# A change to a kernel

A Trainium2 kernel in Tile. Each change is traced through the code before it is run; then its result is given, and at the end why.

## The inputs

From the reference program:

~~~python
D_MODEL = 1024
BATCH = 1
SEQ = 512
DEPTH = 1
DEC_BATCH = 8
DEC_SEQ = 4
PAST_LEN = 4096
PAGE_SIZE = 128
SSD_INNER = D_MODEL
SSD_HEAD_DIM = 64
SSD_HEADS = SSD_INNER // SSD_HEAD_DIM
SSD_GROUPS = 2
SSD_STATE = 64
SSD_CONV = 4
SSD_CONV_CH = SSD_INNER + 2 * SSD_GROUPS * SSD_STATE
MLSTM_INNER = D_MODEL
MLSTM_HEADS = 4
MLSTM_HEAD_DIM = MLSTM_INNER // MLSTM_HEADS
CHUNK = 128
D_FF = ((8 * D_MODEL // 3 + 255) // 256) * 256
FFN_CONV = 3
IN_SPLITS = (SSD_INNER, SSD_CONV_CH, SSD_HEADS, MLSTM_INNER, MLSTM_INNER, MLSTM_INNER,
             2 * MLSTM_HEADS, MLSTM_INNER, 2 * D_MODEL)
N_IN = SSD_INNER + SSD_CONV_CH + SSD_HEADS + 4 * MLSTM_INNER + 2 * MLSTM_HEADS + 2 * D_MODEL
ALPHA = (2 * DEPTH) ** 0.25
BETA = (8 * DEPTH) ** -0.25
EPS = 1e-5
kernel_name = "hybrid_ssd_mlstm_convffn_step"
_first_inputs = setup_inputs
_narrow_inputs = setup_inputs
~~~

The reference program's inputs, by name, type and shape:

~~~text
x_prompt: float32 [1, 512, 1024]
x_sample: float32 [8, 4, 1024]
state_ssd: float32 [1, 8, 16, 64, 64]
state_ssd_conv: float32 [1, 8, 3, 1280]
state_mlstm_c: float32 [1, 8, 4, 256, 256]
state_mlstm_n: float32 [1, 8, 4, 256]
state_mlstm_m: float32 [1, 8, 4]
state_ffn_conv: float32 [1, 8, 2, 5632]
w_in: float32 [1, 1024, 8472]
ssd_conv_w: float32 [1, 4, 1280]
ssd_conv_b: float32 [1, 1280]
ssd_dt_bias: float32 [1, 16]
ssd_a_log: float32 [1, 16]
ssd_d: float32 [1, 16]
ssd_norm_w: float32 [1, 1024]
mlstm_gate_b: float32 [1, 8]
mlstm_norm_w: float32 [1, 1024]
w_branch_a: float32 [1, 1024, 1024]
w_branch_b: float32 [1, 1024, 1024]
w_out: float32 [1, 1024, 1024]
ln1_g: float32 [1, 1024]
ln1_b: float32 [1, 1024]
ffn_w_up: float32 [1, 1024, 5632]
ffn_conv_w: float32 [1, 3, 5632]
ffn_conv_b: float32 [1, 5632]
ffn_w_down: float32 [1, 2816, 1024]
ln2_g: float32 [1, 1024]
ln2_b: float32 [1, 1024]
~~~

## The kernel

This version passes the check below. Parts that the changes do not touch are left out, as marked.

~~~python
from contextlib import ExitStack
import concourse.bass as bass
import concourse.tile as tile
from concourse import mybir
from concourse._compat import with_exitstack
F32 = mybir.dt.float32
F32R = mybir.dt.float32r
BF16 = mybir.dt.bfloat16
AF = mybir.ActivationFunctionType
ALU = mybir.AluOpType
PSUM = bass.MemoryType.PSUM
T = 544
TP = 512
HF = ((0, 272), (272, 544))
NB = 8
DFF = 2816
NF = DFF // 128
ALPHA = 2.0 ** 0.25
EPS = 1e-5
BIG = 2.0 ** 100
_P = {}
_n = 0
for _name, _w in (
    ("rb", 1), ("cw", 40), ("cb", 10), ("dd", 8), ("nw", 8), ("mw", 8),
    ("g1", 8), ("b1", 8), ("g2", 8), ("b2", 8), ("fw", 132), ("fb", 44),
    ("arow", 1), ("m0", 8),
):
    _P[_name] = (_n, _n + _w)
    _n += _w
NPRM = _n
_C = {}
_n = 0
for _name, _w in (
    ("ident", 128), ("tri", 128), ("tri32", 32), ("mean", 128), ("ones", 128), ("bm", 8),
    ("bmq", 256), ("sgn", 1), ("sela", 16), ("selm", 4), ("selg", 128), ("m8", 8), ("g2", 2),
    ("rg", 64),
):
    _C[_name] = (_n, _n + _w)
    _n += _w
NCON = _n
@with_exitstack
def hybrid_step(ctx: ExitStack, tc: tile.TileContext, h):
    nc = tc.nc
    V, S, G, PE = nc.vector, nc.scalar, nc.gpsimd, nc.tensor
    con = ctx.enter_context(tc.tile_pool(name="con", bufs=1))
    wp = ctx.enter_context(tc.tile_pool(name="wp", bufs=2))
    kt = ctx.enter_context(tc.tile_pool(name="kt", bufs=1))
    pmm = ctx.enter_context(tc.tile_pool(name="pmm", bufs=4, space=PSUM))
    pms = ctx.enter_context(tc.tile_pool(name="pms", bufs=4, space=PSUM))
    def xt(name, dt=F32R):
        return kt.tile([128, T], dt, tag="x", name=name, bufs=16)
    def yt(shape, name, dt=F32):
        return kt.tile(shape, dt, tag="y", name=name, bufs=32)
    def qt(shape, name, dt=F32):
        return kt.tile(shape, dt, tag="q", name=name, bufs=12)
    def mm_ps(name="mm"):
        return pmm.tile([128, 512], F32, tag="mm", name=name)
    def ps(name="ps"):
        return pms.tile([128, 512], F32, tag="ps", name=name)
    def split(hi, lo, src, scale=None):
        if scale is None:
            S.copy(hi, src)
            V.tensor_sub(lo, src, hi.bitcast(F32))
        else:
            S.activation(hi, src, AF.Copy, scale=scale)
            V.scalar_tensor_tensor(lo, src, scale, hi.bitcast(F32), ALU.mult, ALU.subtract)
    def w_tiles():
        raw = wp.tile([128, 1024], F32, tag="raw", name="wraw", bufs=3)
        wh = wp.tile([128, 1024], F32R, tag="wh", name="wh", bufs=2)
        wl = wp.tile([128, 1024], F32R, tag="wl", name="wl", bufs=2)
        return raw, wh, wl
    def load_w(src, n=1024):
        with tc.high_priority(offset=1000000):
            return load_w_(src, n)
    def load_w_(src, n):
        raw, wh, wl = w_tiles()
        nc.sync.dma_start(out=raw[:, :n], in_=src)
        split(wh[:, :n], wl[:, :n], raw[:, :n])
        return wh, wl
    def gemm_k(psl, w0, w1, x, first, last, halves=(0, 1)):
        xh, xl = x
        for p, hf in zip(psl, halves):
            a, b = HF[hf]
            PE.matmul(p[:, :272], w0, xh[:, a:b], start=first, stop=False)
            PE.matmul(p[:, :272], w0, xl[:, a:b], start=False, stop=False)
        for p, hf in zip(psl, halves):
            a, b = HF[hf]
            PE.matmul(p[:, :272], w1, xh[:, a:b], start=False, stop=last)
    def gemm(srcs, X, halves=(0, 1)):
        if not isinstance(srcs, list):
            srcs = [(srcs, 8)]
        psl = [mm_ps() for _ in halves]
        kk = 0
        for src, nk in srcs:
            wh, wl = load_w(src, nk * 128)
            for k in range(nk):
                c = slice(k * 128, k * 128 + 128)
                gemm_k(psl, wh[:, c], wl[:, c], X[kk], kk == 0, kk == len(X) - 1, halves)
                kk += 1
        return psl
    epsc = con.tile([128, 3], F32, name="epsc")
    V.memset(epsc[:, 0:1], EPS)
    V.memset(epsc[:, 1:2], -0.5)
    V.memset(epsc[:, 2:3], 4 * EPS)
    warm = yt([128, 128], "warm", BF16)
    V.memset(warm, 1.0)
    S.copy(warm[:, 0:1], epsc[:, 0:1])
    pwarm = ps("pwarm")
    for i in range(36):
        PE.matmul(pwarm[:, 0:128], warm, warm, start=True, stop=True)
    X = []
    psf = [[mm_ps(), mm_ps()] for _ in range(2)] + [[ps(), ps()] for _ in range(2)]
    prm = con.tile([128, NPRM], F32, name="prm")
    cst = con.tile([128, NCON], F32, name="cst")
    for k2 in range(4):
        raw, wh, wl = w_tiles()
        for k in (2 * k2, 2 * k2 + 1):
            c = slice((k % 2) * 512, (k % 2) * 512 + 512)
            xr = yt([128, T], "xraw")
            nc.sync.dma_start(out=xr, in_=h["xT"][k])
            nc.scalar.dma_start(out=raw[:, c], in_=h["w0"][k])
            X.append((xt("xh"), xt("xl")))
            split(X[k][0], X[k][1], xr)
            split(wh[:, c], wl[:, c], raw[:, c])
            for i in range(4):
                d = slice((k % 2) * 512 + i * 128, (k % 2) * 512 + i * 128 + 128)
                gemm_k(psf[i], wh[:, d], wl[:, d], X[k], k == 0, k == 7)
    nc.scalar.dma_start(out=prm, in_=h["prm"])
    nc.scalar.dma_start(out=cst, in_=h["cst"])
    def P(name, i=None, n=1):
        a, b = _P[name]
        return prm[:, a:b] if i is None else prm[:, a + i : a + i + n]
    def C(name):
        a, b = _C[name]
        return cst[:, a:b]
    ident = C("ident")
    sela = con.tile([64, 16], F32R, name="sela")
    V.tensor_copy(sela, C("sela")[0:64])
    selw = con.tile([64, 4], F32R, name="selw")
    V.tensor_copy(selw, C("selm")[0:64])
    selm = con.tile([64, 4], F32R, name="selm")
    V.tensor_scalar(selm, C("selm")[0:64], -1.0, None, ALU.mult)
    identb = con.tile([128, 128], BF16, name="identb")
    V.tensor_copy(identb, ident)
    mneg = con.tile([128, 4, 128], BF16, name="mneg")
    V.tensor_scalar(
        mneg, C("tri").unsqueeze(1).to_broadcast([128, 4, 128]), BIG, -BIG, ALU.mult, ALU.add
    )
    mneg32 = con.tile([128, 16, 32], BF16, name="mneg32")
    V.memset(mneg32, 0.0)
    V.tensor_scalar(
        mneg32[0:32], C("tri32")[0:32].unsqueeze(1).to_broadcast([32, 16, 32]), BIG, -BIG,
        ALU.mult, ALU.add,
    )
    w1 = h["w1"]
    OFF = dict(z=0, xs=8, q=15, k=23, v=31, o=39, ga=47, gb=55)
    mixp = ExitStack()
    big = mixp.enter_context(tc.tile_pool(name="big", bufs=1))
    work = mixp.enter_context(tc.tile_pool(name="work", bufs=1))
    def w2(shape, name, dt=F32):
        return work.tile(shape, dt, tag="w2", name=name, bufs=5)
    def w4(shape, name, dt=F32):
        return work.tile(shape, dt, tag="w4", name=name, bufs=3)
    def tiny(shape, name, dt=F32):
        return work.tile(shape, dt, tag="tiny", name=name, bufs=6)
    tm = big.tile([128, 5, 128], F32, name="tm")
    mHL = big.tile([64, T], F32R, name="mHL")
    wHL = big.tile([64, T], F32R, name="wHL")
    wcb = big.tile([128, 4, 12], F32, name="wcb")
    wse = big.tile([32, 4], F32, name="wse")
    dend = big.tile([32, 16], F32, name="dend")
    mo = big.tile([36, 9], F32, name="mo")
    smp = big.tile([128, 24, 32], F32, name="smp")
    def hl(dst, src, a):
        n = a.stop - a.start
        G.memset(dst.bitcast(F32), 0.0)
        S.copy(dst[0:n], src[a])
        (V if a.start else G).tensor_sub(dst[32 : 32 + n], src[a], dst[0:n].bitcast(F32))
    R = slice(32, 36)
    def row(n, name):
        return qt([n, T], name)
    rmask = row(36, "rmask")
    nc.scalar.dma_start(out=rmask, in_=h["rmask"])
    u = row(68, "u")
    for p, (a, b) in zip(psf[0], HF):
        V.tensor_scalar(
            u[:, a:b], p[0:68, :272], P("rb")[0:68], C("sgn")[0:68], ALU.add, ALU.mult
        )
    ea, w_, lw, z0 = (row(36, n) for n in ("ea", "w_", "lw", "z0"))
# ... lines 190 to 192 left out
    S.activation(ea, ea, AF.Exp, scale=-1.0)
    V.tensor_scalar(w_, ea, 1.0, None, ALU.add)
    S.activation(lw, w_, AF.Ln)
    V.scalar_tensor_tensor(w_, w_, -1.0, ea, ALU.add, ALU.subtract)
    V.tensor_scalar(ea, ea, -0.5, 1.0, ALU.mult, ALU.add)
    V.tensor_mul(w_, w_, ea)
    V.scalar_tensor_tensor(w_, u[0:36], 0.0, w_, ALU.max, ALU.subtract)
# ... lines 200 to 208 left out
    acs = row(16, "acs")
    V.tensor_tensor_scan(acs, rmask[0:16], dtar[0:16], 0.0, ALU.mult, ALU.add)
    ecs = row(16, "ecs")
    S.activation(ecs, acs, AF.Exp)
    V.tensor_scalar(rt[64:80], acs, -1.0, None, ALU.mult)
    aHL = qt([64, T], "aHL", F32R)
    hl(aHL, acs, slice(0, 16))
    eHL = qt([64, T], "eHL", F32R)
    hl(eHL, ecs, slice(0, 16))
    lf, bcu, gr = ea, w_, u
    V.tensor_scalar(lf[R], sp[R], -1.0, None, ALU.mult)
    V.tensor_tensor_scan(bcu[R], rmask[R], lf[R], 0.0, ALU.mult, ALU.add)
    V.tensor_copy(gr[R], u[64:68])
    V.tensor_sub(gr[R], gr[R], bcu[R])
# ... lines 223 to 227 left out
    mrow, mt, mp, wi = lw, ea, w_, z0
    V.tensor_tensor_scan(mrow[R], z0[R], gr[R], 0.0, ALU.add, ALU.max)
    hl(mHL, mrow, R)
    V.tensor_add(mt[R], bcu[R], mrow[R])
    V.tensor_scalar(mp[R, 0:128], mrow[R, 0:128], -1.0, None, ALU.mult)
    V.tensor_sub(
        mp[R, 128:512].rearrange("p (c t) -> p c t", c=3),
# ... lines 235 to 246 left out
    V.tensor_copy(mo[R, 1:9], mt[R, 515:544:4])
    nc.gpsimd.dma_start(out=h["o_m"], in_=mo[R])
    wb = tiny([36, 4, 12], "wb")
    id4 = ident[R, R].unsqueeze(2)
# ... lines 251 to 256 left out
    pw = ps("pw")
    PE.matmul(pw[:, 0:48], C("ones")[R], wb[R].rearrange("p h e -> p (h e)"), start=True, stop=True)
    V.tensor_copy(wcb, pw[:, 0:48].rearrange("p (h e) -> p h e", h=4))
    ws = tiny([128, 32], "ws")
# ... lines 261 to 287 left out
    xs = [yt([128, T], "xs") for _ in range(8)]
    def conv(j, psl):
        raw = yt([128, 571], "craw")
        G.memset(raw[:, 0:3], 0.0)
        rs_ = raw[:, 515:571].rearrange("p (b i) -> p b i", b=8)
        G.tensor_copy(rs_[:, :, 0:3], hist[:, j])
        with tc.high_priority(offset=1000000):
            S.copy(raw[:, 3:275], psl[0][:, :272])
            S.copy(raw[:, 275:515], psl[1][:, :240])
            S.copy(rs_[:, :, 3:7], psl[1][:, 240:272].rearrange("p (b i) -> p b i", b=8))
        G.tensor_copy(cvo[:, j, 0:3], raw[:, 512:515])
        G.tensor_copy(cvo[:, j, 3:27].rearrange("p (b i) -> p b i", b=8), rs_[:, :, 4:7])
# ... lines 300 to 303 left out
        for t in range(1, 3):
            V.scalar_tensor_tensor(
                acc[:, 0:568], raw[:, t : t + 568], P("cw", 4 * j + t), acc[:, 0:568],
                ALU.mult, ALU.add,
            )
        dst = bt if j == 8 else ct if j == 9 else xs[j]
        V.scalar_tensor_tensor(
            dst[:, 0:512], raw[:, 3:515], P("cw", 4 * j + 3), acc[:, 0:512], ALU.mult, ALU.add
# ... lines 312 to 325 left out
    SM = slice(512, 544)
# ... lines 327 to 393 left out
        py = ps("py")
# ... lines 395 to 440 left out
        V.tensor_copy(on, C("ones")[0:64])
# ... lines 442 to 448 left out
        PE.matmul(p3, identb, mneg32, start=False, stop=True)
# ... lines 450 to 534 left out
        py = ps("py")
# ... lines 536 to 546 left out
    def qkv_head(hd):
        out = []
        for s in range(3):
            for d in range(2):
                j = 2 * hd + d
                psl = gemm(w1[OFF["qkv"[s]] + j], X)
                t_ = qt([128, T], "qkv"[s])
                for p, (a, b) in zip(psl, HF):
                    S.copy(t_[:, a:b], p[:, :272])
                G.tensor_copy(smp[:, 8 * s + j], t_[:, SM])
                out.append(t_)
        return out[0:2], out[2:4], out[4:6]
    heads = [qkv_head(hd) for hd in range(2)]
    sq = yt([128, T], "sqsum")
    Y = []
    for j in range(8):
        psl = gemm(w1[OFF["z"] + j], X)
# ... lines 564 to 575 left out
        split(yh, yl, xs[j], scale=P("nw", j))
        Y.append((yh, yl))
    rsa = big.tile([128, T], F32, name="rsa")
# ... lines 579 to 582 left out
    S.activation(rsa, rsa, AF.Exp, scale=-0.5)
# ... lines 584 to 598 left out
    def mlstm_head(hd, q, k, v):
        pwm = ps("pwm")
        p3 = pwm.rearrange("p (c t) -> p c t", c=4)
        PE.matmul(p3, identb, mneg, start=True, stop=False)
# ... lines 603 to 609 left out
        for c in range(4):
            tk = slice(c * 128, c * 128 + 128)
            for d in range(2):
                PE.matmul(pss[:, tk], k[d][:, tk], q[d][:, tk], start=d == 0, stop=d == 1)
# ... lines 614 to 620 left out
        for z in range(2):
            pv, pk = ps("pv"), ps("pk")
            for t_, p in ((v, pv), (k, pk)):
                for c in range(2):
                    for d in range(2):
                        o = c * 256 + d * 128
                        s = (2 * z + c) * 128
                        PE.transpose(p[:, o : o + 128], t_[d][:, s : s + 128], ident)
            S.copy(v1[:, 2 * z : 2 * z + 2, 0:256], pv.rearrange("p (c e) -> p c e", c=2))
            for c in range(2):
                V.tensor_scalar(
# ... lines 632 to 635 left out
        PE.matmul(
            pw, selw[0:36, hd : hd + 1].to_broadcast([36, 128]), wHL[0:36, 0:512], start=True, stop=True
        )
        for d in range(2):
            V.tensor_mul(q[d][:, 128:512], q[d][:, 128:512], pw[:, 128:512])
        num = w4([128, 4, 257], "num")
        ss = tiny([128, 4], "ss")
        cm = None
        for c in range(4):
            tk = slice(c * 128, c * 128 + 128)
            pn = ps("pn")
            PE.matmul(pn[:, 0:257], sw[:, c], v1[:, c, 0:257], start=True, stop=c == 0)
            if c:
                for d in range(2):
                    PE.matmul(pn[:, 0:257], q[d][:, tk], cm[:, d], start=False, stop=d == 1)
            S.activation(num[:, c, 0:256], pn[:, 0:256], AF.Square, accum_out=ss[:, c : c + 1])
            S.copy(num[:, c], pn[:, 0:257])
            cn = w2([128, 2, 257], "cmat")
            for d in range(2):
                pc = ps("pc")
                PE.matmul(
                    pc[:, 0:257], kw[:, c, d * 128 : d * 128 + 128], v1[:, c, 0:257], start=True, stop=True
                )
                if c:
                    V.scalar_tensor_tensor(
                        cn[:, d], cm[:, d], wcb[:, hd, c : c + 1], pc[:, 0:257], ALU.mult, ALU.add
                    )
                else:
                    V.tensor_copy(cn[:, d], pc[:, 0:257])
            cm = cn
        nc.gpsimd.dma_start(out=h["o_cp"][:, hd], in_=cm)
        rr = normalise(num, 128, tm[:, 0:4, 96 + hd], ss, 4)
        for c in range(4):
            V.tensor_scalar(num[:, c, 0:256], num[:, c, 0:256], rr[:, c : c + 1], None, ALU.mult)
        for d in range(2):
            ph = ps("ph")
            for c in range(4):
                PE.transpose(
                    ph[:, c * 128 : c * 128 + 128], num[:, c, d * 128 : d * 128 + 128], ident
                )
            S.copy(hmt[2 * hd + d][:, 0:512], ph)
    def mlstm_samples():
        tmc = tm[0:32, 4]
        pwm = ps("pwm")
        p3 = pwm[:, 0:128].rearrange("p (h t) -> p h t", h=4)
        PE.matmul(p3, identb, mneg32[:, 0:4], start=True, stop=False)
        for hd in range(4):
            PE.matmul(
                p3[:, hd], selm[0:36, hd : hd + 1].to_broadcast([36, 128]), mHL[0:36, SM],
                start=False, stop=hd == 3,
            )
        wt = tiny([32, 4, 32], "wts")
# ... lines 688 to 704 left out
        for z in range(2):
            pv, pk = ps("pv"), ps("pk")
            for j in range(4):
                PE.transpose(pv[0:32, j * 128 : j * 128 + 128], smp[:, 16 + 4 * z + j], ident)
                PE.transpose(pk[0:32, j * 128 : j * 128 + 128], smp[:, 8 + 4 * z + j], ident)
            S.copy(v1[:, 2 * z : 2 * z + 2, 0:256], pv[0:32].rearrange("p (h e) -> p h e", h=2))
            kw = w2([32, 2, 256], "kws")
            for i in range(2):
# ... lines 713 to 716 left out
            o = kst[:, 2 * z : 2 * z + 2]
            S.copy(o[0:32], kw)
            S.copy(o[64:96], kw)
            V.tensor_sub(o[32:64], kw, o[0:32].bitcast(F32))
            V.tensor_sub(o[96:128], kw, o[0:32].bitcast(F32))
        vst = w4([128, 4, 258], "vst", F32R)
        S.copy(vst[0:32], v1)
        S.copy(vst[32:64], v1)
        V.tensor_sub(vst[64:96], v1, vst[0:32].bitcast(F32))
        V.tensor_sub(vst[96:128], v1, vst[0:32].bitcast(F32))
        pw = ps("pw")
        for hd in range(4):
            PE.matmul(
                pw[:, hd * 32 : hd * 32 + 32], selw[0:36, hd : hd + 1].to_broadcast([36, 128]),
                wHL[0:36, SM], start=True, stop=True,
            )
        qs = w2([128, 4, 2, 32], "qs")
# ... lines 734 to 737 left out
        qp = [w2([128, 4, 2, 32], "qp", F32R) for _ in range(2)]
        split(qp[0], qp[1], qs)
        nums = [w2([32, 2, 257], "nums") for _ in range(2)]
        ss = tiny([128, 4], "ss")
        bmq = C("bmq").rearrange("p (b t) -> p b t", b=8)
        for hd in range(4):
            qm = []
            for d in range(2):
                t_ = qt([128, 576], "qm", F32R)
                G.memset(t_[:, 512:576].bitcast(F32), 0.0)
                o = t_[:, 0:512].rearrange("p (b a t) -> p b a t", b=8, a=2)
                for part in range(2):
# ... lines 750 to 752 left out
                    )
                qm.append(t_)
            pi = ps("pi")
            for b in range(8):
                c0 = qt([128, 2, 258], "c0")
                nc.sync.dma_start(out=c0, in_=h["c0"][hd, b])
                ch, cl = qt([128, 2, 258], "c0h", F32R), qt([128, 2, 258], "c0l", F32R)
                split(ch, cl, c0)
                for d in range(2):
                    for m_ in (ch, cl):
                        PE.matmul(
                            pi[:, 0:258], qm[d][:, 64 * b : 64 * b + 128], m_[:, d],
                            start=b == 0 and d == 0 and m_ is ch, stop=b == 7 and d == 1 and m_ is cl,
                        )
                if b == 0:
                    PE.matmul(pi[0:32, 0:257], sw[:, hd], v1[:, hd, 0:257], start=False, stop=False)
                vm = qt([128, 258], "vm", F32R)
                S.activation(vm, vst[:, hd].bitcast(F32), AF.Copy, scale=C("bm")[:, b : b + 1])
                for d in range(2):
                    pc = ps("pc")
                    PE.matmul(
                        pc[:, 0:258], kst[:, hd, d * 128 : d * 128 + 128], vm, start=True, stop=True
                    )
                    V.scalar_tensor_tensor(
                        c0[:, d], c0[:, d], wcb[:, hd, 4 + b : 5 + b], pc[:, 0:258], ALU.mult, ALU.add
                    )
                nc.gpsimd.dma_start(out=h["o_cs"][hd, b], in_=c0)
            it = w2([32, 257], "it")
            S.copy(it, pi[32:64, 0:257])
            num = nums[hd // 2][:, hd % 2]
            V.tensor_add(num, pi[0:32, 0:257], it)
            S.activation(it[:, 0:256], num[:, 0:256], AF.Square, accum_out=ss[0:32, hd : hd + 1])
        for z in range(2):
            rr = normalise(nums[z], 32, tmc[:, 96 + 2 * z : 98 + 2 * z], ss[:, 2 * z : 2 * z + 2], 2)
            for i in range(2):
                o = nums[z][:, i, 0:256]
                V.tensor_scalar(o, o, rr[0:32, i : i + 1], None, ALU.mult)
        ph = ps("ph")
        for hd in range(4):
            for d in range(2):
                j = 2 * hd + d
                PE.transpose(
                    ph[:, j * 32 : j * 32 + 32], nums[hd // 2][:, hd % 2, d * 128 : d * 128 + 128], ident[0:32, 0:32]
                )
        for j in range(8):
            V.tensor_copy(hmt[j][:, SM], ph[:, j * 32 : j * 32 + 32])
    for hd in range(4):
        mlstm_head(hd, *heads[hd])
        if hd < 2:
            heads.append(qkv_head(hd + 2))
    mlstm_samples()
    av = []
    for j in range(8):
        pg = gemm(w1[OFF["ga"] + j], X)
        t_ = yt([128, T], "av")
        for p, (a, b) in zip(pg, HF):
            S.activation(t_[:, a:b], p[:, :272], AF.Tanh, scale=0.5)
        V.scalar_tensor_tensor(t_, t_, 1.0, rsa, ALU.add, ALU.mult)
        pa = gemm(h["wa"][j], Y)
        for p, (a, b) in zip(pa, HF):
            V.tensor_mul(t_[:, a:b], t_[:, a:b], p[:, :272])
        av.append(t_)
    H = []
    for j in range(8):
        psl = gemm(w1[OFF["o"] + j], X)
        t_ = qt([128, T], "og")
        for p, (a, b) in zip(psl, HF):
            S.activation(t_[:, a:b], p[:, :272], AF.Tanh, scale=0.5)
        V.scalar_tensor_tensor(hmt[j], t_, 1.0, hmt[j], ALU.add, ALU.mult)
        V.tensor_scalar(hmt[j], hmt[j], P("mw", j), None, ALU.mult)
        hh, hl_ = yt([128, T], "hh", F32R), yt([128, T], "hl", F32R)
        split(hh, hl_, hmt[j], scale=0.5)
        H.append((hh, hl_))
    M = []
    for j in range(8):
        pg = gemm(w1[OFF["gb"] + j], X)
        t_ = qt([128, T], "gb")
        for p, (a, b) in zip(pg, HF):
            last_tanh = S.activation(t_[:, a:b], p[:, :272], AF.Tanh, scale=0.5)
        pb = gemm(h["wb"][j], H)
        for p, (a, b) in zip(pb, HF):
            V.scalar_tensor_tensor(t_[:, a:b], t_[:, a:b], 1.0, p[:, :272], ALU.add, ALU.mult)
        V.tensor_add(t_, t_, av[j])
        mh, ml = yt([128, T], "mh", F32R), yt([128, T], "ml", F32R)
        split(mh, ml, t_, scale=0.5)
        M.append((mh, ml))
    mixp.close()
    ffn = ExitStack()
    fp = ffn.enter_context(tc.tile_pool(name="fp", bufs=1))
    def ft(shape, name):
        return fp.tile(shape, F32, tag="fw", name=name, bufs=12)
    def lt(name, bufs):
        return fp.tile([128, 272], F32, tag=name, name=name, bufs=bufs)
    table = "natural_log_exp_and_others"
    class Norm:
        def __init__(self, r, hf, g, b, emit):
            self.r = [t[:, slice(*HF[hf])] for t in r]
            self.hf, self.g, self.b, self.emit = hf, g, b, emit
            self.sum, self.sq = lt("lsum", 1), lt("lsqs", 1)
        def tile(self, k):
            if k == 0:
                G.tensor_copy(self.sum, self.r[0])
            elif k < 7:
                G.tensor_add(self.sum, self.sum, self.r[k])
            else:
                self.last()
        def off_centre(self, k):
            V.scalar_tensor_tensor(self.r[k], self.c, -1.0 / 896.0, self.r[k], ALU.mult, ALU.add)
        def centre(self):
            self.c = ps("pcen")[:, :272]
            PE.matmul(self.c, C("ones"), self.sum, start=True, stop=True)
            for k in range(7):
                self.off_centre(k)
                s = self.sq if k == 0 else lt("lsq", 2)
                S.activation(s, self.r[k], AF.Square)
                if k:
                    G.tensor_add(self.sq, self.sq, s)
        def last(self):
            d = self.r[7]
            self.off_centre(7)
            s = lt("lsq", 2)
            S.activation(s, d, AF.Square)
            self.dl, self.va = ps("pdel")[:, :272], ps("pvar")[:, :272]
            PE.matmul(self.dl, C("mean"), d, start=True, stop=True)
            PE.matmul(self.va, C("mean"), self.sq, start=True, stop=False)
            PE.matmul(self.va, C("mean"), s, start=False, stop=True)
        def finish(self):
            rs = lt("lrs", 1)
            S.activation(rs, self.dl, AF.Square)
            V.tensor_sub(rs, self.va, rs)
            S.activation(rs, rs, AF.Ln, bias=epsc[:, 0:1])
            S.activation(rs, rs, AF.Exp, scale=-0.5)
            for k in range(8):
                V.tensor_sub(self.r[k], self.r[k], self.dl)
            for k in range(8):
                V.scalar_tensor_tensor(
                    self.r[k], self.r[k], P(self.g, k), rs, ALU.mult, ALU.mult
                )
                self.emit(k, self.hf, self.r[k], P(self.b, k))
    xres = [yt([128, T], "xres") for _ in range(8)]
    for k in range(8):
        nc.gpsimd.dma_start(out=xres[k], in_=h["xT"][k])
    X1 = [(xt("x1h"), xt("x1l")) for _ in range(8)]
    def emit1(k, hf, x, b):
        hi, lo = (t[:, slice(*HF[hf])] for t in X1[k])
        S.activation(hi, x, AF.Identity, bias=b)
        V.scalar_tensor_tensor(lo, x, b, hi.bitcast(F32), ALU.add, ALU.subtract)
    def wo(ln, j):
        (p,) = gemm(h["wo"][j], M, (ln.hf,))
        V.scalar_tensor_tensor(ln.r[j], ln.r[j], ALPHA, p[:, :272], ALU.mult, ALU.add)
        ln.tile(j)
    with tc.issue_after(last_tanh.ins):
        S.preload_act_table_set(table)
    ln = [Norm(xres, hf, "g1", "b1", emit1) for hf in range(2)]
    for j in range(7):
        wo(ln[0], j)
    ln[0].centre()
    wo(ln[0], 7)
    for j in range(2):
        wo(ln[1], j)
    ln[0].finish()
    for j in range(2, 7):
        wo(ln[1], j)
    fh = fp.tile([128, 44, 8, 2], F32, name="fh")
    nc.gpsimd.dma_start(out=fh, in_=h["fconv"])
    fo = fp.tile([128, 44, 18], F32, name="fo")
    def up_raw(j):
        raw = ft([128, 562], "fraw")
        G.memset(raw[:, 0:2], 0.0)
        G.tensor_copy(raw[:, 514:562].rearrange("p (b i) -> p b i", b=8)[:, :, 0:2], fh[:, j])
        return raw
    def up_a(raw, p):
        S.copy(raw[:, 2:274], p[:, :272])
    def up_b(raw, p, j):
        rs_ = raw[:, 514:562].rearrange("p (b i) -> p b i", b=8)
        S.copy(raw[:, 274:514], p[:, :240])
        S.copy(rs_[:, :, 2:6], p[:, 240:272].rearrange("p (b i) -> p b i", b=8))
        G.tensor_copy(fo[:, j, 0:2], raw[:, 512:514])
        G.tensor_copy(fo[:, j, 2:18].rearrange("p (b i) -> p b i", b=8), rs_[:, :, 4:6])
        acc = ft([128, 562], "facc")
        S.activation(
            acc[:, 0:560], raw[:, 0:560], AF.Identity, bias=P("fb", j), scale=P("fw", 3 * j)
        )
        for t in range(1, 3):
            V.scalar_tensor_tensor(
                acc[:, 0:560], raw[:, t : t + 560], P("fw", 3 * j + t), acc[:, 0:560], ALU.mult, ALU.add
            )
        return acc
    HS = []
    def up_out(gate, val):
        ins = S.activation(gate[:, 0:560], gate[:, 0:560], AF.Silu)
        hp = ft([128, T], "hp")
        V.tensor_mul(hp[:, 0:512], gate[:, 0:512], val[:, 0:512])
        sv = [x[:, 514:562].rearrange("p (b i) -> p b i", b=8)[:, :, 0:4] for x in (gate, val)]
        V.tensor_mul(hp[:, 512:544].rearrange("p (b i) -> p b i", b=8), sv[0], sv[1])
        new = qt if len(HS) < 6 else yt
        hi, lo = new([128, T], "fh_", F32R), new([128, T], "fl_", F32R)
        split(hi, lo, hp)
        HS.append((hi, lo))
        return ins
    NA = 3
    raws = {}
    ln[1].centre()
    wo(ln[1], 7)
    for f in range(NA):
        for j in (f, f + NF):
            raws[j] = up_raw(j)
            up_a(raws[j], gemm(h["wu"][j], X1, (0,))[0])
        if f == 0:
            ln[1].finish()
    for f in range(NF):
        accs = []
        for j in (f, f + NF):
            if f < NA:
                accs.append(up_b(raws[j], gemm(h["wu"][j], X1, (1,))[0], j))
            else:
                psl = gemm(h["wu"][j], X1)
                raw = up_raw(j)
                up_a(raw, psl[0])
                accs.append(up_b(raw, psl[1], j))
        last_silu = up_out(*accs)
    nc.gpsimd.dma_start(out=h["o_fconv"], in_=fo)
    r2 = [ft([128, T], "r2") for _ in range(8)]
    def emit2(k, hf, x, b):
        S.activation(x, x, AF.Identity, bias=b)
        nc.sync.dma_start(out=h["o_y"][k, :, slice(*HF[hf])], in_=x)
    def down(ln, j):
        srcs = [(h["wd"][j, :, 0:1024], 8), (h["wd"][j, :, 1024:2048], 8), (h["wd"][j, :, 2048:2816], 6)]
        (p,) = gemm(srcs, HS, (ln.hf,))
        for t, y in ((X1[j][0], p[:, :272]), (X1[j][1], ln.r[j])):
            x = t[:, slice(*HF[ln.hf])].bitcast(F32)
            V.scalar_tensor_tensor(ln.r[j], x, ALPHA, y, ALU.mult, ALU.add)
        ln.tile(j)
    with tc.issue_after(last_silu.ins):
        S.preload_act_table_set(table)
    ln = [Norm(r2, hf, "g2", "b2", emit2) for hf in range(2)]
    for i in range(2):
        for j in range(8):
            if j == 7:
                ln[i].centre()
            down(ln[i], j)
            if i == 1 and j == 0:
                ln[0].finish()
    ln[1].finish()
    ffn.close()
def _constants():
    import numpy as np
    c = np.zeros((128, NCON), np.float32)
    def put(name, a):
        lo, hi = _C[name]
        a = np.asarray(a, np.float32)
        assert a.shape[1] == hi - lo, name
        c[: a.shape[0], lo:hi] = a
    i = np.arange(128)
    e = np.arange(16)
    s = np.arange(32)
    put("ident", np.eye(128))
    put("tri", i[:, None] <= i[None, :])
    put("tri32", (s[:, None] // 4 == s[None, :] // 4) & (s[:, None] <= s[None, :]))
    put("mean", np.full((128, 128), 1.0 / 1024.0))
    put("ones", np.ones((128, 128)))
    put("bm", (i[:, None] % 32) // 4 == np.arange(8)[None, :])
    put("bmq", np.broadcast_to((np.arange(8)[:, None] == s[None, :] // 4).reshape(1, 256), (128, 256)))
    put("sela", i[:64, None] % 32 == e[None, :])
    put("selm", i[:64, None] % 32 == np.arange(4)[None, :])
    put("selg", e[:, None] // 8 == i[None, :] // 64)
    put("m8", e[:, None] % 8 == np.arange(8)[None, :])
    put("g2", e[:, None] // 8 == np.arange(2)[None, :])
    put("rg", i[:, None] % 64 == np.arange(64)[None, :])
    sg = np.ones((68, 1))
    sg[32:36] = -1.0
    put("sgn", sg)
    return c
_OUTS = {
    "o_y": (8, 128, 544), "o_hp": (128, 8, 64), "o_hs": (8, 128, 8, 64), "o_sconv": (128, 10, 27),
    "o_cp": (128, 4, 2, 257), "o_cs": (4, 8, 128, 2, 258), "o_m": (4, 9), "o_fconv": (128, 44, 18),
}
def kernel(**inputs):
    import numpy as np
    import concourse.bacc as _bacc
    import concourse.tile as _tile
    from concourse.bass_utils import run_bass_kernel_spmd as _run
    a = {k: np.asarray(v) for k, v in inputs.items()}
    f32 = np.float32
    def blocks(w):
        K, N = w.shape
        return np.ascontiguousarray(
            w.reshape(K // 128, 128, N // 128, 128).transpose(2, 1, 0, 3).reshape(N // 128, 128, K)
        )
    def chan(v):
        return v.reshape(-1, 128).T
    d = {}
    x = np.concatenate([a["x_prompt"].reshape(512, 1024), a["x_sample"].reshape(32, 1024)], 0)
    d["xT"] = np.ascontiguousarray(x.T.reshape(8, 128, 544))
    w = a["w_in"][0]
    cuts = np.cumsum([0, 1024, 1280, 16, 1024, 1024, 1024, 8, 1024, 2048])
# ... lines 1049 to 1060 left out
    d["wb"] = blocks(a["w_branch_b"][0])
    d["wo"] = blocks(a["w_out"][0])
    d["wu"] = blocks(a["ffn_w_up"][0])
    d["wd"] = blocks(a["ffn_w_down"][0])
    prm = np.zeros((128, NPRM), f32)
    def put(name, val):
        lo, hi = _P[name]
        prm[: val.shape[0], lo:hi] = val
# ... lines 1069 to 1077 left out
    put("mw", chan(a["mlstm_norm_w"][0]))
    put("g1", chan(a["ln1_g"][0]))
    put("b1", chan(a["ln1_b"][0]))
    put("g2", chan(a["ln2_g"][0]))
    put("b2", chan(a["ln2_b"][0]))
    put("fw", a["ffn_conv_w"][0].reshape(3, 44, 128).transpose(2, 1, 0).reshape(128, 132))
    put("fb", chan(a["ffn_conv_b"][0]))
    put("arow", a["ssd_a_log"][0][:, None])
    m0 = np.zeros((36, 8), f32)
    m0[32:36] = a["state_mlstm_m"][0].T
    put("m0", m0)
    d["prm"] = prm
    d["cst"] = _constants()
    rmask = np.ones((36, 544), f32)
    rmask[:, 0:512:128] = 0.0
    rmask[:, 512::4] = 0.0
# ... lines 1094 to 1102 left out
    d["c0"] = np.ascontiguousarray(cn.reshape(8, 4, 2, 128, 258).transpose(1, 0, 3, 2, 4))
    e = np.arange(64)[:, None, None]
    m = np.arange(128)[None, None, :]
    d["selp"] = (e % 32 == 8 * (m // 64) + np.arange(8)[None, :, None]).astype(f32)
    nc = _bacc.Bacc("TRN2", target_bir_lowering=False, num_devices=1)
    arrays, hd = {}, {}
    for name, arr in d.items():
        arrays[f"in_{name}"] = arr
        hd[name] = nc.dram_tensor(f"in_{name}", arr.shape, F32, kind="ExternalInput").ap()
    for name, shape in _OUTS.items():
        hd[name] = nc.dram_tensor(f"out_{name}", shape, F32, kind="ExternalOutput").ap()
    with _tile.TileContext(nc, schedule_with_timeline_sim=True) as tc:
        hybrid_step(tc, hd)
    r = _run(nc, [arrays], core_ids=[0]).results[0]
# ... lines 1117 to 1133 left out
    outs = (y_p, y_s, ssd_p, ssd_s, sc_p, sc_s, cp[..., :256], cs[..., :256], cp[..., 256], cs[..., 256],
            m_p, m_s, fc_p, fc_s)
    return tuple(np.ascontiguousarray(t) for t in outs)
~~~

## The check

Each version is built for the chip and then run in the instruction-level simulator with its race detector on. The run must end, and the outputs must be finite and agree with the reference within bounds. A version can fail by a data race, a semaphore race, a deadlock, NaN or inf, wrong values, a read of memory that it has not written, or a refusal by the build. The simulator fills memory that was never written with NaN and refuses most reads of bytes that still belong to an earlier tile. Tile gives a tile its slot at its first write; tiles of one tag take their slots in the order in which the code first writes them, while other ready work may be reordered; a deadlock over slots is found when the kernel is built.

## Change 1, to the kernel above

~~~diff
--- before.py
+++ after.py
@@ -1,4 +1,4 @@
-from contextlib import ExitStack
+from contextlib import ExitStack, contextmanager
 import concourse.bass as bass
 import concourse.tile as tile
 from concourse import mybir
@@ -69,13 +69,30 @@
         wh = wp.tile([128, 1024], F32R, tag="wh", name="wh", bufs=2)
         wl = wp.tile([128, 1024], F32R, tag="wl", name="wl", bufs=2)
         return raw, wh, wl
-    def load_w(src, n=1024):
+    side = []
+    def load_w(src, n=1024, share=False):
         with tc.high_priority(offset=1000000):
-            return load_w_(src, n)
-    def load_w_(src, n):
+            out = load_w_(src, n, share)
+        if side and next(side[0], None) is None:
+            side.pop(0)
+        return out
+    def flush():
+        while side:
+            for _ in side.pop(0):
+                pass
+    @contextmanager
+    def behind_weights():
+        with tc.issue_after(last_split[0].ins), tc.issue_after(last_split[1].ins):
+            yield
+    last_split = [None, None]
+    def load_w_(src, n, share):
         raw, wh, wl = w_tiles()
         nc.sync.dma_start(out=raw[:, :n], in_=src)
-        split(wh[:, :n], wl[:, :n], raw[:, :n])
+        last_split[0] = S.copy(wh[:, :n], raw[:, :n])
+        m = 640 if share else n
+        last_split[1] = V.tensor_sub(wl[:, :m], raw[:, :m], wh[:, :m].bitcast(F32))
+        if m < n:
+            G.tensor_sub(wl[:, m:n], raw[:, m:n], wh[:, m:n].bitcast(F32))
         return wh, wl
     def gemm_k(psl, w0, w1, x, first, last, halves=(0, 1)):
         xh, xl = x
@@ -86,13 +103,13 @@
         for p, hf in zip(psl, halves):
             a, b = HF[hf]
             PE.matmul(p[:, :272], w1, xh[:, a:b], start=False, stop=last)
-    def gemm(srcs, X, halves=(0, 1)):
+    def gemm(srcs, X, halves=(0, 1), share=False):
         if not isinstance(srcs, list):
             srcs = [(srcs, 8)]
         psl = [mm_ps() for _ in halves]
         kk = 0
         for src, nk in srcs:
-            wh, wl = load_w(src, nk * 128)
+            wh, wl = load_w(src, nk * 128, share)
             for k in range(nk):
                 c = slice(k * 128, k * 128 + 128)
                 gemm_k(psl, wh[:, c], wl[:, c], X[kk], kk == 0, kk == len(X) - 1, halves)
@@ -823,6 +840,9 @@
         hh, hl_ = yt([128, T], "hh", F32R), yt([128, T], "hl", F32R)
         split(hh, hl_, hmt[j], scale=0.5)
         H.append((hh, hl_))
+    xres = [qt([128, T], "xres") for _ in range(8)]
+    for k in range(8):
+        nc.gpsimd.dma_start(out=xres[k], in_=h["xT"][k])
     M = []
     for j in range(8):
         pg = gemm(w1[OFF["gb"] + j], X)
@@ -845,74 +865,105 @@
         return fp.tile([128, 272], F32, tag=name, name=name, bufs=bufs)
     table = "natural_log_exp_and_others"
     class Norm:
-        def __init__(self, r, hf, g, b, emit):
+        N0 = 6
+        def __init__(self, r, hf, g, b, emit, sums):
             self.r = [t[:, slice(*HF[hf])] for t in r]
             self.hf, self.g, self.b, self.emit = hf, g, b, emit
-            self.sum, self.sq = lt("lsum", 1), lt("lsqs", 1)
-        def tile(self, k):
-            if k == 0:
-                G.tensor_copy(self.sum, self.r[0])
-            elif k < 7:
-                G.tensor_add(self.sum, self.sum, self.r[k])
+            self.sum, self.sq = (t[:, slice(*HF[hf])] for t in sums)
+        def before(self, k):
+            if k >= self.N0:
+                V.scalar_tensor_tensor(self.r[k], self.r[k], ALPHA, self.neg, ALU.mult, ALU.add)
+        def tile(self, k, p):
+            if k < self.N0:
+                V.scalar_tensor_tensor(self.r[k], self.r[k], ALPHA, p, ALU.mult, ALU.add)
+                if k == 0:
+                    G.tensor_copy(self.sum, self.r[0])
+                else:
+                    G.tensor_add(self.sum, self.sum, self.r[k])
+                if k == self.N0 - 1:
+                    self.centre()
             else:
-                self.last()
-        def off_centre(self, k):
-            V.scalar_tensor_tensor(self.r[k], self.c, -1.0 / 896.0, self.r[k], ALU.mult, ALU.add)
+                V.tensor_add(self.r[k], self.r[k], p)
+                self.late(k)
         def centre(self):
-            self.c = ps("pcen")[:, :272]
-            PE.matmul(self.c, C("ones"), self.sum, start=True, stop=True)
-            for k in range(7):
-                self.off_centre(k)
+            c = ps("pcen")[:, :272]
+            PE.matmul(c, C("ones"), self.sum, start=True, stop=True)
+            self.neg = self.sum
+            V.tensor_scalar(self.neg, c, -1.0 / (128 * self.N0), None, ALU.mult)
+            for k in range(self.N0):
+                V.tensor_add(self.r[k], self.r[k], self.neg)
                 s = self.sq if k == 0 else lt("lsq", 2)
                 S.activation(s, self.r[k], AF.Square)
                 if k:
                     G.tensor_add(self.sq, self.sq, s)
-        def last(self):
-            d = self.r[7]
-            self.off_centre(7)
+        def late(self, k):
             s = lt("lsq", 2)
-            S.activation(s, d, AF.Square)
-            self.dl, self.va = ps("pdel")[:, :272], ps("pvar")[:, :272]
-            PE.matmul(self.dl, C("mean"), d, start=True, stop=True)
-            PE.matmul(self.va, C("mean"), self.sq, start=True, stop=False)
-            PE.matmul(self.va, C("mean"), s, start=False, stop=True)
-        def finish(self):
-            rs = lt("lrs", 1)
+            S.activation(s, self.r[k], AF.Square)
+            first, last = k == self.N0, k == 7
+            if first:
+                self.dl, self.va = ps("pdel")[:, :272], ps("pvar")[:, :272]
+                PE.matmul(self.va, C("mean"), self.sq, start=True, stop=False)
+            PE.matmul(self.dl, C("mean"), self.r[k], start=first, stop=last)
+            PE.matmul(self.va, C("mean"), s, start=False, stop=last)
+        def finish(self, n):
+            dl, rs = self.neg, lt("lrs", 1)
+            S.copy(dl, self.dl)
             S.activation(rs, self.dl, AF.Square)
             V.tensor_sub(rs, self.va, rs)
             S.activation(rs, rs, AF.Ln, bias=epsc[:, 0:1])
             S.activation(rs, rs, AF.Exp, scale=-0.5)
             for k in range(8):
-                V.tensor_sub(self.r[k], self.r[k], self.dl)
+                if k < 5:
+                    V.tensor_sub(self.r[k], self.r[k], self.dl)
+                else:
+                    G.tensor_sub(self.r[k], self.r[k], dl)
+                if k == 4:
+                    yield 1
             for k in range(8):
+                if k % n == 0:
+                    yield 1
                 V.scalar_tensor_tensor(
                     self.r[k], self.r[k], P(self.g, k), rs, ALU.mult, ALU.mult
                 )
                 self.emit(k, self.hf, self.r[k], P(self.b, k))
-    xres = [yt([128, T], "xres") for _ in range(8)]
-    for k in range(8):
-        nc.gpsimd.dma_start(out=xres[k], in_=h["xT"][k])
+        def finish_aside(self, n):
+            def pieces():
+                it = self.finish(n)
+                while True:
+                    with behind_weights():
+                        if next(it, None) is None:
+                            return
+                    yield 1
+            side.append(pieces())
+        def finish_now(self):
+            for _ in self.finish(8):
+                pass
+    JW, JD = 2, 7
     X1 = [(xt("x1h"), xt("x1l")) for _ in range(8)]
     def emit1(k, hf, x, b):
         hi, lo = (t[:, slice(*HF[hf])] for t in X1[k])
         S.activation(hi, x, AF.Identity, bias=b)
         V.scalar_tensor_tensor(lo, x, b, hi.bitcast(F32), ALU.add, ALU.subtract)
-    def wo(ln, j):
-        (p,) = gemm(h["wo"][j], M, (ln.hf,))
-        V.scalar_tensor_tensor(ln.r[j], ln.r[j], ALPHA, p[:, :272], ALU.mult, ALU.add)
-        ln.tile(j)
+    def in_order(product, ln, n):
+        for j in range(n):
+            product(ln, j)
+        for j in range(n, 8):
+            product(ln[:1], j)
+        ln[0].finish_aside(2 if n < 3 else 4)
+        for j in range(n, 8):
+            product(ln[1:], j)
+        flush()
+    def wo(lns, j):
+        for ln in lns:
+            ln.before(j)
+        psl = gemm(h["wo"][j], M, [ln.hf for ln in lns], len(lns) == 1)
+        for ln, p in zip(lns, psl):
+            ln.tile(j, p[:, :272])
     with tc.issue_after(last_tanh.ins):
         S.preload_act_table_set(table)
-    ln = [Norm(xres, hf, "g1", "b1", emit1) for hf in range(2)]
-    for j in range(7):
-        wo(ln[0], j)
-    ln[0].centre()
-    wo(ln[0], 7)
-    for j in range(2):
-        wo(ln[1], j)
-    ln[0].finish()
-    for j in range(2, 7):
-        wo(ln[1], j)
+    sums = [yt([128, T], "lsum") for _ in range(2)]
+    ln = [Norm(xres, hf, "g1", "b1", emit1, sums) for hf in range(2)]
+    in_order(wo, ln, JW)
     fh = fp.tile([128, 44, 8, 2], F32, name="fh")
     nc.gpsimd.dma_start(out=fh, in_=h["fconv"])
     fo = fp.tile([128, 44, 18], F32, name="fo")
@@ -952,19 +1003,17 @@
         return ins
     NA = 3
     raws = {}
-    ln[1].centre()
-    wo(ln[1], 7)
+    ln[1].finish_aside(2)
     for f in range(NA):
         for j in (f, f + NF):
             raws[j] = up_raw(j)
-            up_a(raws[j], gemm(h["wu"][j], X1, (0,))[0])
-        if f == 0:
-            ln[1].finish()
+            up_a(raws[j], gemm(h["wu"][j], X1, (0,), True)[0])
+    flush()
     for f in range(NF):
         accs = []
         for j in (f, f + NF):
             if f < NA:
-                accs.append(up_b(raws[j], gemm(h["wu"][j], X1, (1,))[0], j))
+                accs.append(up_b(raws[j], gemm(h["wu"][j], X1, (1,), True)[0], j))
             else:
                 psl = gemm(h["wu"][j], X1)
                 raw = up_raw(j)
@@ -976,24 +1025,21 @@
     def emit2(k, hf, x, b):
         S.activation(x, x, AF.Identity, bias=b)
         nc.sync.dma_start(out=h["o_y"][k, :, slice(*HF[hf])], in_=x)
-    def down(ln, j):
+    def down(lns, j):
         srcs = [(h["wd"][j, :, 0:1024], 8), (h["wd"][j, :, 1024:2048], 8), (h["wd"][j, :, 2048:2816], 6)]
-        (p,) = gemm(srcs, HS, (ln.hf,))
-        for t, y in ((X1[j][0], p[:, :272]), (X1[j][1], ln.r[j])):
-            x = t[:, slice(*HF[ln.hf])].bitcast(F32)
-            V.scalar_tensor_tensor(ln.r[j], x, ALPHA, y, ALU.mult, ALU.add)
-        ln.tile(j)
+        for ln in lns:
+            x = [t[:, slice(*HF[ln.hf])].bitcast(F32) for t in X1[j]]
+            G.tensor_add(ln.r[j], x[0], x[1])
+            ln.before(j)
+        psl = gemm(srcs, HS, [ln.hf for ln in lns])
+        for ln, p in zip(lns, psl):
+            ln.tile(j, p[:, :272])
     with tc.issue_after(last_silu.ins):
         S.preload_act_table_set(table)
-    ln = [Norm(r2, hf, "g2", "b2", emit2) for hf in range(2)]
-    for i in range(2):
-        for j in range(8):
-            if j == 7:
-                ln[i].centre()
-            down(ln[i], j)
-            if i == 1 and j == 0:
-                ln[0].finish()
-    ln[1].finish()
+    sums = [ft([128, T], "lsum") for _ in range(2)]
+    ln = [Norm(r2, hf, "g2", "b2", emit2, sums) for hf in range(2)]
+    in_order(down, ln, JD)
+    ln[1].finish_now()
     ffn.close()
 def _constants():
     import numpy as np
~~~

### Trace

1. Hunks in order.
 (a) Import of `contextmanager`.
 (b) `load_w` gains `share`, a list `side` of generators, `flush`, `behind_weights` and `last_split`. The low part of a weight may be split between V (columns 0:640) and G (640:1024). Tags raw, wh, wl.
 (c) `gemm` passes `share` on.
 (d) `xres` moves from tag y to tag q, loaded before the M loop.
 (e) `Norm`: N0 = 6, sums in two shared [128, T] tiles, `before`, `late`, and `finish` as a generator. Tags lsum and lsqs go; lsq and lrs stay; PSUM tag ps.
 (f) `in_order`, `wo` over several halves, JW = 2; sums in tag y.
 (g) Up projection: `finish_aside`, `share`, `flush`.
 (h) `down` over several halves, residual built by G, JD = 7; sums in tag fw.

2. Generators. `next(side[0], None)` gets 1 from each `yield 1` and None at the end, so `side.pop(0)` happens only on exhaustion. In `pieces`, the `yield 1` stands outside `with behind_weights()`, so no edge context stays open across other code. `last_split` is filled by `load_w_` before `side` is advanced, and the advance lies outside `high_priority`. A piece calls only `emit1` or `emit2`, neither of which loads weights, so a running generator is never re-entered.

3. Piece counts. With n = 2, the stops are k == 4 of the first loop, then k = 0, 2, 4, 6 of the second: five yields and a sixth call that ends. After `finish_aside(2)` for ln[0], products j = 2..7 of ln[1] make six loads, so the sixth call finishes k = 6, 7. For ln[1], the loop `f in range(NA)` makes 3 × 2 = 6 loads, again exact. With n = 4 there are four calls; `down` for j = 7 makes three loads and `flush()` takes the fourth. No `emit` is lost: each reaches k = 7.

4. Can the up products read X1 before it is written? `emit1` for half 0 is traced entirely before `in_order` returns, ahead of `gemm(h["wu"][j], X1, (0,), True)`. Half 1 is complete at the `flush()` before the second f loop. In the code's order every read follows its writes, and Tile derives the dependency from the accesses.

5. Norm arithmetic. For k = 0..5, `r = ALPHA*r + p` and the sum is built by G. At k = 5, `neg = -c/(128*6)`, with c the total over 768 channels, so tiles 0..5 then have zero total. For k = 6, 7, `before` gives `ALPHA*r + neg`, and `tile` adds p: the same shift. `self.neg` exists because `centre` ran at k = 5. The mean of the shifted values is (sum r6 + sum r7)/1024, which `self.dl` accumulates with start at k = 6 and stop at k = 7. `self.va` gets sq (k = 0..5), then s6 and s7. Variance is va − dl², and subtracting dl from all eight is right. In `down`, G writes x_hi + x_lo into r first, so ALPHA·(hi + lo) + p equals the old value up to rounding.

6. Accumulation groups. The dl and va groups are open together from k = 6 to k = 7. The Trainium skill's PSUM page says a `first_mm` clears bits over its whole bank in the written quadrants, which would harm two groups in one bank. Here `ps("pdel")` and `ps("pvar")` are separate 512-column F32 tiles, one full bank each, so neither start touches the other.

7. Does `neg` get overwritten too early? `self.neg = self.sum` aliases the sum slice: the matmul reads the sum, then `V.tensor_scalar(self.neg, c, ...)` writes over it, after the read that feeds c. Later `S.copy(dl, self.dl)` writes the same bytes; the last reader of neg, `before(7)`, feeds r[7], which feeds dl itself. That chain orders it. G then subtracts `dl` from SBUF for k = 5..7, so no GpSimd operand is in PSUM. Each V instruction has at most one PSUM tensor (r with p, va with rs, r with dl).

8. Slots of tag q (12). xres takes 8 after the og tiles, which are freed by their `scalar_tensor_tensor`. The gb tiles use the other 4; each dies at its own `split(mh, ml, t_)`. The first HS tiles want 12 q slots: they need `up_b` of half 1, hence X1 half 1, hence the end of ln[1]'s finish, the last reader of xres. HS follows xres; no earlier step needs HS.

9. Slots of tag y (32). At M step j: 16 H, 8 − j av before the add, 2j M; after av[j] is released, 24 + j + 1, which is 32 at j = 7. xres is not among them during that loop. Afterwards H goes and sums takes 2 beside 16 M. HS later puts (22 − 6) × 2 = 32 tiles into y, so both sums must be dead: their last use is dl and sq in the Norm-1 finishes, flushed before the second f loop. Nothing in those finishes waits on HS.

10. Tag fw (12): r2 is 8 and sums 2, so 10, after raw, acc and hp have died. T = 544 is below 562. Both halves of r2 are written by G before `before` or `tile` reads them, and both `sum` and `sq` halves by their k = 0 writes.

11. PSUM tag ps (4). For wo the first-write order is pcen0, pvar0, pdel0, pcen1, pvar1, pdel1. pcen is freed by one V read. pvar1 can take pcen0's slot; pdel1 can take pcen1's. For down: pcen0 and pcen1 at j = 5, then pvar0, pdel0, pvar1, pdel1 at j = 6: four slots and no more requested. Tag mm needs 2 per double product out of 4. Both fit.

12. Could the `issue_after` edges close a cycle? Pieces of S and V stand behind the newest weight split. That split needs a raw, wh and wl slot, hence the matmuls of two loads before, hence earlier mm slots, freed by `tile` of the other Norm or by `up_a`. For ln[1] products none of these reads ln[0]'s finish output. For the up products they read X1 half 0 only, and the pieces then pending belong to ln[1]. For ln[1]'s down, the matmuls read HS, and its G residual reads X1. The chain never returns to the piece; lrs with one buffer just waits for the earlier finish to end.

13. The G share: `G.tensor_sub(wl[:, m:n], raw..., wh....bitcast(F32))` covers 640:1024 while V covers 0:640, so wl is complete. `share` is only used with n = 1024. The operands are all SBUF, and G already writes an F32R tile in `hl`. As the skill's SBUF page has it, V and G may block each other on the shared port, a cost in time only.

14. Space: lsum and lsqs leave the fp pool, and the new tiles use existing slots of adequate width (q holds 576 columns, y 571). The parts left out of mlstm and normalise are not touched.

15. Weighing: no fault found. The riskiest new access is the reuse of the sum bytes as `neg` and then `dl`, closed by the data chain through `before(7)` and `late(7)`; next the 12-slot q tag, closed by HS depending on the end of ln[1]'s finish. The forecast is that it passes, the residual doubt being slot ordering under the scheduler with the new edges.

Verdict before the run: it passes the check (chance of passing: 85 in 100).

### Result

The version passed the check.

## Why change 1 passed

A near version read memory that it had not written, or went out of bounds:

~~~text
RuntimeError: Attempt to read data for sbuf tensor x1h_7663 (id: 800) accessed memory that's potentially conflicting with
  - xl_338 (line 51, id: 42)
~~~

From that version to this one:

~~~diff
--- before.py
+++ after.py
@@ -77,4 +77,8 @@
             side.pop(0)
         return out
+    def flush():
+        while side:
+            for _ in side.pop(0):
+                pass
     @contextmanager
     def behind_weights():
@@ -863,8 +867,8 @@
     class Norm:
         N0 = 6
-        def __init__(self, r, hf, g, b, emit):
+        def __init__(self, r, hf, g, b, emit, sums):
             self.r = [t[:, slice(*HF[hf])] for t in r]
             self.hf, self.g, self.b, self.emit = hf, g, b, emit
-            self.sum, self.sq = lt("lsum", 1), lt("lsqs", 1)
+            self.sum, self.sq = (t[:, slice(*HF[hf])] for t in sums)
         def before(self, k):
             if k >= self.N0:
@@ -923,5 +927,5 @@
                 )
                 self.emit(k, self.hf, self.r[k], P(self.b, k))
-        def finish_aside(self, n=2):
+        def finish_aside(self, n):
             def pieces():
                 it = self.finish(n)
@@ -935,5 +939,5 @@
             for _ in self.finish(8):
                 pass
-    JW, JD = 4, 5
+    JW, JD = 2, 7
     X1 = [(xt("x1h"), xt("x1l")) for _ in range(8)]
     def emit1(k, hf, x, b):
@@ -946,7 +950,8 @@
         for j in range(n, 8):
             product(ln[:1], j)
-        ln[0].finish_aside()
+        ln[0].finish_aside(2 if n < 3 else 4)
         for j in range(n, 8):
             product(ln[1:], j)
+        flush()
     def wo(lns, j):
         for ln in lns:
@@ -957,5 +962,6 @@
     with tc.issue_after(last_tanh.ins):
         S.preload_act_table_set(table)
-    ln = [Norm(xres, hf, "g1", "b1", emit1) for hf in range(2)]
+    sums = [yt([128, T], "lsum") for _ in range(2)]
+    ln = [Norm(xres, hf, "g1", "b1", emit1, sums) for hf in range(2)]
     in_order(wo, ln, JW)
     fh = fp.tile([128, 44, 8, 2], F32, name="fh")
@@ -998,9 +1004,10 @@
     NA = 3
     raws = {}
-    ln[1].finish_aside()
+    ln[1].finish_aside(2)
     for f in range(NA):
         for j in (f, f + NF):
             raws[j] = up_raw(j)
             up_a(raws[j], gemm(h["wu"][j], X1, (0,), True)[0])
+    flush()
     for f in range(NF):
         accs = []
@@ -1030,5 +1037,6 @@
     with tc.issue_after(last_silu.ins):
         S.preload_act_table_set(table)
-    ln = [Norm(r2, hf, "g2", "b2", emit2) for hf in range(2)]
+    sums = [ft([128, T], "lsum") for _ in range(2)]
+    ln = [Norm(r2, hf, "g2", "b2", emit2, sums) for hf in range(2)]
     in_order(down, ln, JD)
     ln[1].finish_now()
~~~

The pass hangs on one rule in the code: a read of X1 must be traced after the `emit1` that writes it, because Tile takes dependencies from traced order. `load_w` advances one piece of `finish` per weight load, so the loads, or a `flush()` after them, must cover the pieces before the next product reads X1.

With n = 2 there are six calls. `JW, JD = 2, 7` leaves six ln[1] products, so the sixth call emits k = 6, 7; `flush()` in `in_order` guarantees it whatever the count. The up loop likewise makes six loads for ln[1], again followed by `flush()`.

The near version had JW = 4, the same six calls and no flush. Four ln[1] products ran four calls, emitting k = 0..3. The first up load ran the fifth, k = 4, 5, and its matmuls then read all of X1 half 0 with tiles 6 and 7 unwritten. This fits the message: x1h read where `xl_338` still stood. Which k it was is not named; 6 is likely, the first that the loop meets.

Its ln[1] generator would also have had only four of the six loads left, leaving half 1 short (not run). The single-buffer `lt("lsum", 1)` did not deadlock over slots: such a deadlock is found at the build, and the message is the simulator's refusal of a read, which comes after the build.

On a chip. No chip run of this version is shown, and a pass in the simulator leaves that open.

The trace in hindsight. The forecast was right. Steps 3 and 4 decided it: five yields and a sixth ending call, six ln[1] products, six up loads, and four calls against three loads plus `flush()` for `down`, all recounted correct. Step 15 ranks the neg/dl byte reuse as riskiest; the near run shows that the piece count was the closer edge, which steps 3 and 4 had already closed. Step 9 misplaces one read: `sq` is last read by the `self.va` matmul in `late` at k = 6, not in `finish`; that is earlier, so its conclusion stands. The build and run settle the doubt about slot order under the new `issue_after` edges, for this version in the simulator. Step 14 sets aside left-out parts; no verdict rests on them.

To carry over. Where a change spreads writes over a generator advanced once per weight load, count its calls against the loads traced before the first consumer, and check that a drain such as `flush()` stands before that read.
